# A change to a kernel

A Trainium2 kernel in raw Bass. Each change is traced through the code before it is run; then its result is given, and at the end why.

## The inputs

From the reference program:

~~~python
D_MODEL = 1024
BATCH = 1
SEQ = 256
DEPTH = 2
N_MIXERS = 2
N_HGRN_LAYERS = (DEPTH + 1) // 2
N_DSA_LAYERS = DEPTH // 2
HGRN_EXPAND = 128
HGRN_HEADS = D_MODEL // HGRN_EXPAND
HGRN_DK = HGRN_EXPAND
HGRN_DV = D_MODEL // HGRN_HEADS
HGRN_CHUNK = 32
ATT_HEADS = 16
ATT_HEAD_DIM = D_MODEL // ATT_HEADS
ATT_KV_HEADS = 2
ATT_GROUP = ATT_HEADS // ATT_KV_HEADS
IDX_HEADS = 8
IDX_HEAD_DIM = 64
TOPK_MAX = 256
Q_BLOCK = 128
DSA_SPLITS = (ATT_HEADS * ATT_HEAD_DIM, ATT_KV_HEADS * ATT_HEAD_DIM, ATT_KV_HEADS * ATT_HEAD_DIM,
              IDX_HEADS * IDX_HEAD_DIM, IDX_HEAD_DIM, IDX_HEADS)
DSA_IN_WIDTH = sum(DSA_SPLITS)
REL_BUCKETS = 32
REL_MAX_DIST = 128
D_FF = 2816
CONV_WIDTH = 3
EPS = 1e-6
NEG_BIG = -1e30
TINY = 1e-30
N_EVEN = (DEPTH + 1) // 2
N_ODD = DEPTH // 2
N_NORMS = 6
D_FF_2 = ((8 * D_MODEL // 3 + 127) // 128) * 128
FFN_RES = 0.5
SB_HEADS = 8
SB_HEAD_DIM = 64
SB_WIDTH = SB_HEADS * SB_HEAD_DIM
SB_BLOCK = 128
CONV_CH = D_MODEL // 2
def setup_inputs(seed=0):
    out = dict(first_inputs(seed))
    for name, value in second_inputs(seed + 1).items():
        if name != "x":
            out[name + "_2"] = value
    return out
def setup_inputs(seed=0):
    import zlib
    import numpy as np
    out = dict(_drawn_inputs(seed))
    spreads = {}
    factors = {'gla_b_gate_2': 8.0}
    for name, (base, spread) in spreads.items():
        noise = np.random.default_rng([zlib.crc32(name.encode()), seed]).standard_normal(out[name].shape)
        drawn = base * np.exp(spread * noise) if base else spread * noise
        out[name] = __import__('jax').numpy.asarray(drawn.astype(out[name].dtype))
    for name, factor in factors.items():
        out[name] = (out[name] * factor).astype(out[name].dtype)
    return out
~~~

## The kernel

This version passes the check below. Parts that the changes do not touch are left out, as marked.

~~~python
from contextlib import ExitStack
import math
import numpy as np
import concourse.bass as bass
from concourse import mybir
F32 = mybir.dt.float32
F32R = mybir.dt.float32r
BF16 = mybir.dt.bfloat16
U8 = mybir.dt.uint8
ALU = mybir.AluOpType
ACT = mybir.ActivationFunctionType
AX_X = mybir.AxisListType.X
P = 128
D = 1024
SEQ = 256
NTB = SEQ // P
NK = D // P
FF = 2816
SLAB = 256
NF = FF // SLAB
RING = 4
EPS = 1e-6
NEG_BIG = -1e30
TAKEN = -3e38
TINY = 1e-30
LN_EDGE = 2.0 ** -60
HG_HEADS = 8
GLA_HEADS = 4
ATT_HEADS = 16
IDX_HEADS = 8
TOP_K = 64
SB_HEADS = 8
CONV_TAPS = 31
GATE_RANK = 16
GLA_TAU = 16.0
SOFTPLUS_EDGE = 20.0
CONV_CHUNKS = 4
CONV_BANK, VALUE_BANK = 7, 5
Z_BANK = (0, 1, 2, 3, 2, 3, 4, 6)
TAPS_AHEAD, TAPS_BETWEEN = 64, 8
BUCKETS = 32
MAX_DIST = 128
LEVELS = [1, 2, 4, 8, 16, 32, 64]
DISTS = 3 * P
BIAS_ROWS = 16
WARM_HEADS = 3
EACH = [slice(c, c + 1, 1) for c in range(NK)]
PAIRS = [slice(c, c + 2, 1) for c in range(0, NK, 2)]
HYB_IN = ((2, 6), (3, 8), (2, 0), (3, 2), (0, 7), (1, 9), (2, 1), (3, 3))
GLA_REST = (0, 1, 2, 3)
FIRST_BANK = 2
DSA_QUERIES, DSA_KEYS = ((0, 0), (1, 1), (3, 2), (0, 3)), 2
CROSS_BANK = {HG_HEADS: 4, GLA_HEADS: 5}
WIDE = 2 * SLAB
HALF_K = NK // 2
HGRN_PAIRS = ((0, 1), (2, 3), (0, 1), (2, 3))
GLA_PAIRS = ((3, 0), (1, 2), (3, 0))
# ... lines 58 to 64 stand in the diff
    c = np.zeros((P, ZEROS), np.float32)
    i = np.arange(P)
    row, col = i[:, None], i[None, :]
    c[:, IDENT:IDENT + P] = np.eye(P)
    c[:, CAUSAL:CAUSAL + P] = np.where(col > row, NEG_BIG, 0.0)
    c[:, STRICT:STRICT + P] = np.where(row >= col, -2.0 ** 100, 0.0)
    c[:, TRI:TRI + P] = np.where(row >= col, -1.0, 0.0)
    c[:, ONES:ONES + P] = -1.0
    dist = np.maximum(255 - np.arange(DISTS), 0)
    exact = BUCKETS // 2
    far = np.maximum(dist, exact).astype(np.float32)
    large = exact + (np.log(far / np.float32(exact)) / np.float32(math.log(MAX_DIST / exact))
                     * np.float32(BUCKETS - exact)).astype(np.int32)
    bucket = np.where(dist < exact, dist, np.minimum(large, BUCKETS - 1))
    c[bucket, ONEHOT + np.arange(DISTS)] = 1.0
    masks = np.zeros((P, len(LEVELS), P), np.float32)
    for n, m in enumerate(LEVELS):
        same = row // (2 * m) == col // (2 * m)
        masks[:, n] = same & (row // m % 2 == 0) & (col // m % 2 == 1)
    return c, masks
def group_of(groups, k):
    return next(n for n, g in enumerate(groups) if k in range(NK)[g])
class Tally:
    def __init__(self):
        self.n = {}
    def __call__(self, sem, more=1):
        self.n[sem] = self.n.get(sem, 0) + more
        return self.n[sem]
class Uses:
    def __init__(self):
        self.uses = [0] * RING
        self.dmas = [0] * RING
    def take(self, slot, dmas=1):
        u = self.uses[slot]
        self.uses[slot] += 1
        self.dmas[slot] += 16 * dmas
        return u, self.dmas[slot]
    def skip(self, slot, n):
        self.uses[slot] += n
        self.dmas[slot] += 16 * n
def build(nc, A, out):
    with ExitStack() as ctx:
        def sb(name, shape, dt=F32):
            return ctx.enter_context(nc.sbuf_tensor(name, shape, dt))
        def sem(name):
            return ctx.enter_context(nc.semaphore(name))
        raw = [sb(f"raw{s}", [P, 2048]) for s in range(RING)]
        w_hi = [sb(f"w_hi{s}", [P, 2048], F32R) for s in range(RING)]
        w_lo = [sb(f"w_lo{s}", [P, 2048], F32R) for s in range(RING)]
        h = sb("h", [P, NTB, D])
        x_pair = sb("x_pair", [P, NK, 2, SEQ], F32R)
        x_hi, x_lo = x_pair[:, :, 0, :], x_pair[:, :, 1, :]
        xn = sb("xn", [P, NTB, D])
        g_hi = sb("g_hi", [P, 2, SEQ], F32R)
        g_lo = sb("g_lo", [P, 2, SEQ], F32R)
# ... lines 120 to 124 left out
        ps = ctx.enter_context(nc.psum_tensor("ps", [P, 8, 512], F32))
# ... lines 126 to 205 left out
        xn_ready, turned, x_hi_done, x_ready = sem("xn_ready"), sem("turned"), sem("x_hi_done"), sem("x_ready")
# ... lines 207 to 241 left out
        def raw_cols(s, a=0, n=SLAB):
            return raw[s][:, :].rearrange("p (c n) -> p c n", c=NK)[:, :, a:a + n]
# ... lines 244 to 298 left out
        first_x = words(4096, NK * SEQ).rearrange("p (k t) -> p k t", t=SEQ)
# ... lines 300 to 303 left out
        def turned_chunks(tb, g, base=4):
            a = tb * 2 + g.start % 2
            return ps[:, base + g.start // 2, :].rearrange("p (c t) -> p c t", t=P)[:, a:a + g.stop - g.start, :]
# ... lines 307 to 312 left out
        def _(sp):
# ... lines 314 to 337 left out
            def load_out(w, slots, order):
                for s in order:
                    load(s, [(raw_rows(s), row_slab(w, slots.index(s) * SLAB))])
# ... lines 341 to 407 left out
            load_out(dsa_out, DSA_OUT, DSA_OUT[1:] + DSA_OUT[:1])
# ... lines 409 to 481 left out
        def _(act):
# ... lines 483 to 559 left out
            def split_block(tb, groups, gains, base=4, at={}):
                before = want(turned, NK // 2) - NK // 2
                for g, gain in zip(groups, gains):
                    if g.start in at:
                        at[g.start]()
                    act.wait_ge(turned, before + (g.stop + 1) // 2)
                    act.activation(block_chunks(x_hi, tb, g), turned_chunks(tb, g, base), ACT.Copy, scale=gain).then_inc(x_hi_done, 1)
            def split_normed(tb, name, i, at={}):
                split_block(tb, EACH, [col(name, i * NK + c) for c in range(NK)], 4, at)
# ... lines 569 to 698 left out
            want(turned, NK)
            for g in PAIRS:
# ... lines 701 to 705 left out
            def linear_attention(H, values, gates, groups, gains):
# ... lines 707 to 723 left out
                for tb in range(NTB):
                    split_block(tb, groups, gains)
# ... lines 726 to 743 left out
            linear_attention(HG_HEADS, two, two, PAIRS, [col("hgrn_gate_norm")] * 4)
# ... lines 745 to 764 left out
                high_part(c_, 0)
                square_h(1, updates)
                high_part(c_, 1)
                split_normed(1, *norm)
                if gain is not None:
                    fetch_gain(gain)
                ffn(conv, f_conv, f)
            normed_ffn(0, ("ffn_norm", 0), 1, conv=True)
            want(half_done, 4)
            want(y_half, 4 * NTB)
            square_h(0, 2)
            split_normed(0, "attn_norm", 1)
            square_h(1, 2)
            split_normed(1, "attn_norm", 1)
            high_one(2)
            high_one(3)
            for s in range(RING):
                made[s] += 1
            for s in range(RING):
                high_one(s, 4 if s == DSA_KEYS else 1)
            dsa = dsa_views()
            def index_relu(bank):
                act.wait_ge(ix_dots, bank + 1)
                act.activation(dsa["relu"][:, bank, :], ps[:, bank % 4, :], ACT.Relu).then_inc(ix_relu, 1)
            q_words = words(0, 2048).rearrange("p (s n) -> p s n", s=RING)
            for bank in range(4):
                index_relu(bank)
            evacuate(0, q_words[:, 0, :])
            for bank in range(4, 6):
                index_relu(bank)
            high_one(0)
            evacuate(1, q_words[:, 1, :])
            high_one(1)
            act.wait_ge(ix_acc, NTB * IDX_HEADS)
            act.wait_ge(slab_used[DSA_KEYS], ring.uses[DSA_KEYS] + 1)
            for j in range(2):
                half = slice(64 * j, 64 * j + 64)
                ins = act.activation(dsa["k"][half, :, j, :], ps[half, 4 + DSA_KEYS, :].rearrange("p (g t) -> p g t", t=SEQ),
                                     ACT.Copy, scale=-64 ** -0.5)
            ins.then_inc(proj_free[DSA_KEYS], 1)
            made[DSA_KEYS] += 1
            high_one(2)
            evacuate(3, q_words[:, 2, :])
            preload(ACT.Exp)
            high_one(3)
            UNITS = NTB * ATT_HEADS
            def exps(n):
                S = (n // ATT_HEADS + 1) * P
                act.wait_ge(at_max, n + 1)
                logit = dsa["a"][:, n // 2 % 3, n % 2, 0:S]
                act.activation(logit, logit, ACT.Exp, scale=-1.0,
                               bias=dsa["att_min"][:, n:n + 1], accum_out=dsa["att_sum"][:, n:n + 1]).then_inc(at_exp, 1)
            for n in range(UNITS):
                if n == 4:
                    evacuate(0, q_words[:, 3, :])
                exps(n)
# ... lines 821 to 827 stand in the diff
            square_when(0, 2 * 3 + 1)
            square_when(0, 2 * 3 + 2)
            split_normed(0, "norm_g_2", 0, {2: lambda: square_part(1, 0, 2 * 3 + 3), 4: lambda: square_part(1, 1, 2 * 3 + 3),
                                            6: lambda: root_of_sum(1)})
            square_when(1, 2 * 3 + 4)
            split_normed(1, "norm_g_2", 0)
            fetch_gain(A["norm_g_2"][0, 1])
            ffn(False, 0, 2)
            updates = 6
            for l in range(2):
                last = FFN_SLOTS[2 + 2 * l][1]
                square_product(0, last, True)
                square_h(0, updates)
                product_half(1, last, True, 0)
                split_normed(0, "norm_g_2", l * 6 + 2,
                             {2: lambda: product_half(1, last, True, 1), 4: lambda: root_of_sum(1)})
                if l == 0:
                    high_one(2)
                square_h(1, updates)
                split_normed(1, "norm_g_2", l * 6 + 2)
                if l == 1:
                    high_one(2)
                high_one(3)
                fetch_gain(A["norm_g_2"][l, 3])
                if l == 0:
                    hyb = hyb_views()
                    def sigmoid_gate(s, half):
                        evacuate(s, hyb["gate"][:, half, :, :].rearrange("p c t -> p (c t)"), func=ACT.Sigmoid, bank=5 + half)
                    def attended_high(b):
                        act.wait_ge(sb_pv, 4 * b + 4)
                        act.activation(x_hi[:, 2 * b:2 * b + 2, :], ps[:, VALUE_BANK, :].rearrange("p (c t) -> p c t", t=SEQ), ACT.Copy)\
                            .then_inc(x_hi_done, 1)
                    def softplus_logs(pair, pairs=1):
                        heads = range(2 * pair, 2 * (pair + pairs))
                        for hd in heads:
                            act.wait_ge(sb_min, hd + 1)
                            logs = hyb["l"][:, hd % 4, :]
                            link(act.activation(logs, logs, ACT.Exp))
                        for hd in heads:
                            logs = hyb["l"][:, hd % 4, :]
                            act.activation(logs, logs, ACT.Ln, bias=1.0).then_inc(sb_ln, 1)
                    def stick_weights(pair):
                        for hd in (2 * pair, 2 * pair + 1):
                            act.wait_ge(sb_rest, hd + 1)
                            if hd >= 4:
                                act.wait_ge(sb_pv, hd - 3)
                            act.activation(hyb["w"][:, hd % 4, :], ps[:, Z_BANK[hd], 0:3 * P], ACT.Exp).then_inc(sb_w, 1)
                    made[2] += 1
                    high_one(2)
                    sigmoid_gate(3, 0)
                    high_one(3)
                    high_one(0)
                    evacuate_pair((0, 1), hyb["v"], banks=(0, 1))
                    high_one(1)
                    evacuate(2, words(0, 512), bank=6)
                    high_one(2)
# ... lines 884 to 919 left out
                else:
# ... lines 921 to 942 left out
                    linear_attention(GLA_HEADS, [(GLA_PAIRS[0], 2)], [(GLA_PAIRS[1], 0), (GLA_PAIRS[2], 2)], EACH,
                                     [col("gla_norm_g_2", c % 2) for c in range(NK)])
# ... lines 945 to 955 left out
        def _(dve):
# ... lines 957 to 990 left out
            def split_block(tb, groups, gains, base=4, at={}):
                for g, gain in zip(groups, gains):
                    if g.start in at:
                        at[g.start]()
                    if g.start % 2 == 0:
                        dve.wait_ge(x_hi_done, want(x_hi_done, 2 // (g.stop - g.start)))
                    dve.scalar_tensor_tensor(block_chunks(x_lo, tb, g), turned_chunks(tb, g, base), gain,
                                             block_chunks(x_hi, tb, g).bitcast(F32), ALU.mult, ALU.subtract).then_inc(x_ready, 1)
            def split_normed(tb, name, i, at={}):
                split_block(tb, EACH, [col(name, i * NK + c) for c in range(NK)], 4, at)
            def whole_first(k):
                dve.wait_ge(turned, NK // 2 + k // 2 + 1)
# ... lines 1003 to 1008 left out
            def scaled_block(tb, between=lambda: None):
# ... lines 1010 to 1012 left out
                for half in range(2):
                    at = slice(half * 512, half * 512 + 512)
                    dve.tensor_scalar(xn[:, tb, at], h[:, tb, at], r, None, ALU.mult).then_inc(xn_ready, 1)
# ... lines 1016 to 1246 left out
            def linear_attention(la, H, dv, groups, gains, value_lows, elsewhere, low_after, last_lows=()):
# ... lines 1248 to 1250 left out
                base = want(la_factors, 0)
# ... lines 1252 to 1269 left out
                def next_level(n, g):
                    m = LEVELS[n]
                    dve.wait_ge(la_factors, base + 2 * n + g + 1)
# ... lines 1273 to 1293 left out
                for g in range(2):
                    dve.wait_ge(la_factors, base + g + 1)
# ... lines 1296 to 1317 left out
                for tb in range(NTB):
# ... lines 1319 to 1327 left out
                    else:
                        split_block(0, groups, gains)
                    for hd in range(H):
# ... lines 1331 to 1334 left out
                        if hd % (H // 2) == H // 2 - 1:
                            ins.then_inc(xn_ready, 1)
                for s in last_lows:
                    low_one(s)
                split_block(1, groups, gains)
# ... lines 1340 to 1356 left out
            for k in range(NK):
                whole_first(k)
            for g in PAIRS:
# ... lines 1360 to 1367 left out
            lb_col = cols[:, row_of["hgrn_lower_bounds"]:row_of["hgrn_lower_bounds"] + NK]
# ... lines 1369 to 1397 left out
            linear_attention(la, HG_HEADS, P, PAIRS, [col("hgrn_gate_norm")] * 4, [3], [0] * RING,
# ... lines 1399 to 1431 left out
                    r = dsa["relu"][:, bank, at * S:at * S + S]
                    if hd == 0:
                        dve.tensor_scalar(score, r, w, None, ALU.mult).then_inc(ix_acc, 1)
                    else:
                        dve.wait_ge(ix_acc, tb * IDX_HEADS + hd)
                        dve.scalar_tensor_tensor(score, r, w, score, ALU.mult, ALU.add).then_inc(ix_acc, 1)
            low_one(0)
            dve.wait_ge(ix_acc, NTB * IDX_HEADS)
            for tb in range(NTB):
                S = (tb + 1) * P
                score = dsa["score"][:, tb, 0:S]
                diag = dsa["score"][:, tb, S - P:S]
                link(dve.tensor_tensor(diag, diag, const[:, CAUSAL:CAUSAL + P], ALU.add))
                rest, src = dsa["rest"][:, 0:S], score
                for _ in range(TOP_K // 8):
                    link(dve.max(top8, src))
                    link(dve.match_replace(rest, top8, src, TAKEN))
                    src = rest
                mask = dsa["mask"][:, tb, 0:S]
                link(dve.tensor_scalar(mask, rest, TAKEN, -NEG_BIG, ALU.is_gt, ALU.mult))
                diag = dsa["mask"][:, tb, S - P:S]
                dve.tensor_tensor(diag, diag, const[:, CAUSAL:CAUSAL + P], ALU.subtract).then_inc(at_mask, 1)
            UNITS = NTB * ATT_HEADS
            def logits(n):
                tb, hd = divmod(n, ATT_HEADS)
                S = (tb + 1) * P
                pair, j = divmod(n, 2)
                dve.wait_ge(at_bias, 4 * tb + hd // 4 + 1)
                dve.wait_ge(at_qk, pair + 1)
                if pair >= 3:
                    dve.wait_ge(at_tr, pair - 2)
                bias = bias_x[:, hd, :] if tb else dsa["bias_0"][:, hd, :]
                dve.tensor_tensor_reduce(dsa["a"][:, pair % 3, j, 0:S], ps[:, AT_BANKS[pair % 2][j], 0:S], bias, 1.0, 3.0e38,
                                         ALU.add, ALU.min,
                                         dsa["att_min"][:, n:n + 1]).then_inc(at_max, 1)
            def copy_turned(pair):
                S = (pair // (ATT_HEADS // 2) + 1) * P
                dve.wait_ge(at_tr, pair + 1)
                if pair >= 2:
                    dve.wait_ge(at_pv, pair - 1)
                dve.tensor_copy(dsa["pt"][:, pair % 2, 0:2 * S], ps[:, TURNED_BANK + pair % 2, 0:2 * S]).then_inc(at_pt, 1)
            def normalise(tb):
                a, z = tb * ATT_HEADS, (tb + 1) * ATT_HEADS
                dve.wait_ge(at_exp, z)
                link(dve.reciprocal(dsa["att_inv"][:, a:z], dsa["att_sum"][:, a:z]))
                dve.wait_ge(at_pv, z // 2)
                for half in range(2):
                    inv = dsa["att_inv"][:, a + 8 * half:a + 8 * half + 8].unsqueeze(2).broadcast_to([P, 8, 64])
                    dve.tensor_tensor(xn[:, tb, half * 512:half * 512 + 512].rearrange("p (h d) -> p h d", d=64),
                                      flat(4 + half).rearrange("p (h d) -> p h d", d=64), inv, ALU.mult).then_inc(xn_ready, 1)
            for pair in range(UNITS // 2 + 2):
                if pair < UNITS // 2:
                    logits(2 * pair)
                    logits(2 * pair + 1)
                if pair == ATT_HEADS // 2 + 3:
# ... lines 1487 to 1496 stand in the diff
            last = FFN_SLOTS[1][1]
            add_block(0, last)
            low_part(FFN_SLOTS[1][3], 0)
            dve.wait_ge(gain_in, want(gain_in, 16))
            final_block(0)
            scaled_block(0, lambda: low_part(FFN_SLOTS[1][3], 1))
            add_half(1, last, 0)
            def second_eps():
                add_eps(1, EPS)
            split_normed(0, "norm_g_2", 0, {2: lambda: add_half(1, last, 1), 4: second_eps, 5: lambda: final_half(1, 0),
                                            6: lambda: final_half(1, 1)})
            scaled_block(1)
            split_normed(1, "norm_g_2", 0)
            for l in range(2):
                ffn(False, 0, 2 + 2 * l)
                after_ffn(2 + 2 * l, ("norm_g_2", l * 6 + 2), True, 2 if l == 0 else None)
                if l == 0:
                    hyb = hyb_views()
                    pad = CONV_TAPS - 1
                    dve.memset(hyb["pad"][:, :, 0:pad], 0.0)
                    for s, n in enumerate((2, 2, 3)):
                        lows.skip(s, n)
                    def gated_half(half, u_slot, gate_slot):
                        for s in (u_slot, gate_slot):
                            used[s] += 1
                            made[s] += 1
                        dve.wait_ge(slab_used[u_slot], used[u_slot] + 1)
                        dve.wait_ge(proj_free[gate_slot], made[gate_slot] + 1)
                        dve.tensor_tensor(hyb["pad"][:, 2 * half:2 * half + 2, pad:pad + SEQ],
                                          ps[:, 4 + half, :].rearrange("p (c t) -> p c t", t=SEQ), hyb["gate"][:, half, :, :],
                                          ALU.mult)\
                            .then_inc(proj_free[u_slot], 1)
                        dve.wait_ge(proj_free[u_slot], made[u_slot] + 1)
                    last_tap = {}
                    taps = [(k, 2 * half + c) for half in range(2) for k in range(CONV_TAPS) for c in range(2)]
                    def convolve(n):
                        for _ in range(n):
                            if not taps:
                                return
                            k, c = taps.pop(0)
                            src, w = hyb["pad"][:, c, k:k + SEQ], col("conv_dw_w_2", k * 4 + c)
                            total = ps[:, CONV_BANK, c % 2 * SEQ:c % 2 * SEQ + SEQ]
                            dst = hyb["co"][:, c, :] if k == CONV_TAPS - 1 else total
                            before = last_tap.get(c % 2)
                            last_tap[c % 2] = want(cv_tap)
                            if before is not None:
                                dve.wait_ge(cv_tap, before)
                            if k == 0:
                                dve.tensor_scalar(dst, src, w, col("conv_dw_b_2", c), ALU.mult, ALU.add).then_inc(cv_tap, 1)
                            else:
                                dve.scalar_tensor_tensor(dst, src, w, total, ALU.mult, ALU.add).then_inc(cv_tap, 1)
                    def stick_bound(hd):
                        dve.wait_ge(sb_z, hd + 1)
                        if hd >= 4:
                            dve.wait_ge(sb_sp, hd - 3)
# ... lines 1552 to 1611 left out
                else:
# ... lines 1613 to 1637 left out
                    linear_attention(la, GLA_HEADS, SLAB, EACH, [col("gla_norm_g_2", c % 2) for c in range(NK)], [], [0] * RING,
# ... lines 1639 to 1650 left out
        def _(pe):
# ... lines 1652 to 1661 left out
            def features(s, bank, a, n, at, fresh=None):
                for k in range(NK):
                    if fresh is not None:
                        pe.wait_ge(x_ready, fresh + max(k + 1, 2 * (bank - 4) + 2))
                    ins = three(ps[0:n, bank, at:at + SEQ], weights(s, k * SLAB + a, n), acts(k), k == 0, k == NK - 1)
                return ins
            def tokens(s, bank, a, n, at, blocks=range(NTB), fresh=None, before_end=None):
                for tb in blocks:
                    for k in range(NK):
                        if before_end is not None and k == NK - 2:
# ... lines 1672 to 1674 left out
                        ins = three(ps[:, bank, at + tb * n:at + tb * n + n], acts(k, tb * P, P), weights(s, k * SLAB + a, n),
                                    k == 0, k == NK - 1)
# ... lines 1677 to 1679 left out
                return features(s, 4 + s, P, P, SEQ)
            def project_four(how, n, fresh=None):
                with pe.Fori(0, n) as i:
                    for s in range(RING):
                        pe.wait_ge(slab_ready[s], i + (used[s] + 2))
                        pe.wait_ge(proj_free[s], i + (made[s] + 1))
                        (how(s) if s or fresh is None else how(s, fresh)).then_inc(slab_used[s], 1)
                for s in range(RING):
                    used[s] += n
                    made[s] += n
            def begin(s):
                pe.wait_ge(slab_ready[s], used[s] + 2)
                pe.wait_ge(proj_free[s], made[s] + 1)
                used[s] += 1
                made[s] += 1
            def project(how, s):
                begin(s)
                how(s).then_inc(slab_used[s], 1)
            def tokens_wide(s, bank, tb, part, fresh=None, turn_at=None):
                for kk in range(HALF_K):
                    k = part * HALF_K + kk
                    if fresh is not None:
                        pe.wait_ge(x_ready, fresh + k + 1)
                    if k == turn_at:
                        turn_block(1)
                    ins = three(ps[:, bank, :], acts(k, tb * P, P), weights(s, kk * WIDE, WIDE), k == 0, k == NK - 1)
                return ins
            def token_part(pair, part, tb, fresh=None, banks=None, turn_at=None):
                s = pair[part]
                if tb == 0:
                    pe.wait_ge(slab_ready[s], used[s] + 2)
                    if part == 0:
                        for q in pair:
                            pe.wait_ge(proj_free[q], made[q] + 1)
                    used[s] += 1
                    made[s] += 1
                ins = tokens_wide(s, 4 + pair[tb] if banks is None else banks[tb], tb, part, fresh, turn_at)
                if tb == NTB - 1:
                    ins.then_inc(slab_used[s], 1)
            def all_copied():
                for s in range(RING):
                    pe.wait_ge(proj_free[s], made[s] + 1)
            def x_new(n=NK):
                return want(x_ready, n) - n
            def x_split(n=NK):
                pe.wait_ge(x_ready, want(x_ready, n))
            def keep_warm(n, bank=7):
                z = zeros.bitcast(BF16)
                for _ in range(n):
                    pe.matmul(ps[:, bank, :], z[:, 0:P], z[:, 0:512], start=True, stop=True, skip_group_check=True)
            def turn_block(tb, base=4):
                for c in range(NK):
                    if c % 4 == 0:
                        pe.wait_ge(xn_ready, want(xn_ready))
                    at = tb * SEQ + c % 2 * P
# ... lines 1735 to 1741 stand in the diff
                        at[tb, k]()
                    if tb == 0 and kk == 0:
                        pe.wait_ge(slab_ready[s], used[s] + 2)
# ... lines 1745 to 1754 stand in the diff
            def project_out(slots, need, at={}, ks=range(NK)):
                for tb in range(NTB):
                    project_block(slots, need, tb, ks, at)
                for s in slots[ks.start // 2:ks.stop // 2]:
                    used[s] += 1
            def turn_after(tb, split):
                pe.wait_ge(x_ready, split)
                turn_block(tb)
            def project_out_turned(slots, groups, warm):
                base = [x_new(len(groups)), x_new(len(groups)), x_new(0)]
                turn_block(0)
                keep_warm(warm, 0)
                project_out(slots, lambda tb, k: base[tb] + group_of(groups, k) + 1,
                            {(0, 4): lambda: turn_after(1, base[1]), (1, 5): lambda: turn_after(0, base[2])})
            def ffn(f, late=False, before_end=lambda: None):
                a, b_, c_, d = FFN_SLOTS[f]
                q0, s0, conv = f * NF, sums_before(f), f < 2
                x0, x1 = x_new(), x_new()
                def turn_tokens(tb):
                    pe.wait_ge(tok_copied, 2 * f + tb + 1)
                    for b in range(2):
                        for g in range(2):
                            c = g * SLAB + b * P
                            ins = pe.transpose(ps[:, 4 + b, g * SEQ + tb * P:g * SEQ + tb * P + P], ff_tok[:, tb, c:c + P], ident)
                        if tb == NTB - 1:
                            ins.then_inc(tok_turned, 1)
                def up_one(after_first):
                    pe.wait_ge(slab_ready[c_], used[c_] + 2)
                    for b in range(2):
                        ins = features(c_, 6 + b, b * P, P, 0)
                        if b == 0:
                            after_first()
                    ins.then_inc(slab_used[c_], 1)
                    pe.wait_ge(slab_ready[d], used[d] + 2)
                    features(d, 6, 0, P, SEQ).then_inc(up_half, 1)
                    features(d, 7, P, P, SEQ).then_inc(slab_used[d], 1)
                def high_sums(s, bank, a):
                    for k in range(NK):
                        at = k * SLAB + a
                        pe.matmul(ps[:, bank, :], w_hi[s][:, at:at + P], x_pair[:, k, :, :].rearrange("p x t -> p (x t)"),
                                  start=k == 0, stop=False, skip_group_check=True)
                def low_sums(s, bank, a):
                    for k in range(NK):
                        at = k * SLAB + a
                        ins = pe.matmul(ps[:, bank, 0:SEQ], w_lo[s][:, at:at + P], x_hi[:, k, :], start=False, stop=k == NK - 1,
                                        skip_group_check=True)
                    return ins
                def up_in_place():
                    pe.wait_ge(slab_ready[c_], used[c_] + NF)
                    for b in range(2):
                        pe.wait_ge(part_sum[0][b], s0 + NF - 2)
                        ins = features(c_, 4 + b, b * P, P, 0)
                    ins.then_inc(slab_used[c_], 1)
                    pe.wait_ge(slab_ready[d], used[d] + NF)
                    features(d, 4, 0, P, SEQ).then_inc(up_half, 1)
# ... lines 1810 to 1835 left out
                turn_at = NK - 1 if late else NK - 2
# ... lines 1837 to 1882 left out
            def linear_attention(la, H, dv, rest, first, later=None):
# ... lines 1884 to 1938 left out
                keep_warm(8)
# ... lines 1940 to 1951 left out
                keep_warm(WARM_HEADS)
# ... lines 1953 to 1960 left out
            keep_warm(3)
            turn_block(0)
            turn_block(1)
# ... lines 1964 to 1966 left out
            for b in range(2):
                for k in range(NK):
                    pe.wait_ge(x_whole, k + 1)
                    at = k * SLAB + b * P
                    ins = pe.matmul(ps[:, FIRST_BANK, b * SEQ:b * SEQ + SEQ], raw[0][:, at:at + P], first_x[:, k, :],
                                    start=k == 0, stop=k == NK - 1, skip_group_check=True)
            ins.then_inc(slab_used[0], 1)
            x_split(len(PAIRS))
# ... lines 1975 to 1986 left out
            project_out_turned(HGRN_OUT, PAIRS, 7)
            ffn(0, False, lambda: turn_block(0))
            x0, x1 = x_new(), x_new()
            begin(0)
            tokens(0, 0, 0, IDX_HEADS + P, 0, [0], x0)
            turn_block(1)
            tokens(0, 0, 0, IDX_HEADS + P, 0, [1], x1).then_inc(slab_used[0], 1)
            begin(1)
# ... lines 1995 to 2013 left out
            begin(0)
# ... lines 2015 to 2017 left out
            index_dots(0)
            index_dots(1)
            features(0, 4, P, P, SEQ).then_inc(slab_used[0], 1)
            index_dots(2)
            for s in (1, 2, 3):
                project(feature_slab, s)
            for s in (0, DSA_KEYS):
                pe.wait_ge(proj_free[s], made[s] + 1)
            pe.wait_ge(ix_relu, 6)
            UNITS = NTB * ATT_HEADS
            PAIRS_IN_BLOCK = ATT_HEADS // 2
            def queries_keys(pair):
                tb, c = divmod(pair, PAIRS_IN_BLOCK)
                S = (tb + 1) * P
                if pair >= 2:
                    pe.wait_ge(at_max, 2 * (pair - 1))
                for j in range(2):
                    rows_of = slice(64 * j, 64 * j + 64)
                    ins = pe.matmul(ps[:, AT_BANKS[pair % 2][j], 0:S], dsa["q"][rows_of, c, tb * P:tb * P + P],
                                    dsa["k"][rows_of, c // (PAIRS_IN_BLOCK // 2), j, 0:S], start=True, stop=True,
                                    skip_group_check=True)
                ins.then_inc(at_qk, 1)
            def turn_probs(pair):
                tb = pair // PAIRS_IN_BLOCK
                if pair >= 2:
                    pe.wait_ge(at_pt, pair - 1)
                for j in range(2):
                    pe.wait_ge(at_exp, 2 * pair + j + 1)
                    for sb_ in range(tb + 1):
                        at = (j * (tb + 1) + sb_) * P
                        ins = pe.transpose(ps[:, TURNED_BANK + pair % 2, at:at + P], dsa["a"][:, pair % 3, j, sb_ * P:sb_ * P + P], ident)
                ins.then_inc(at_tr, 1)
            def values(pair):
                tb, c = divmod(pair, PAIRS_IN_BLOCK)
                if pair == 0:
                    pe.wait_ge(proj_free[0], made[0] + 1)
                pe.wait_ge(at_pt, pair + 1)
                kv = c // (PAIRS_IN_BLOCK // 2) * 64
                if pair == PAIRS_IN_BLOCK:
                    pe.wait_ge(xn_ready, turned_blocks + 2)
                for j in range(2):
                    hd = 2 * c + j
                    o = ps[:, 4 + hd // 8, hd % 8 * 64:hd % 8 * 64 + 64]
                    for sb_ in range(tb + 1):
                        at = (j * (tb + 1) + sb_) * P
                        ins = pe.matmul(o, dsa["pt"][:, pair % 2, at:at + P], dsa["v"][:, sb_, kv:kv + 64],
                                        start=sb_ == 0, stop=sb_ == tb, skip_group_check=True)
                ins.then_inc(at_pv, 1)
            turned_blocks = want(xn_ready, 0)
            queries_keys(0)
            queries_keys(1)
            project(feature_slab, 0)
            for s in range(1, RING):
                pe.wait_ge(proj_free[s], made[s] + 1)
            for pair in range(UNITS // 2 + 3):
                if 0 < pair < UNITS // 2 - 1:
# ... lines 2074 to 2084 stand in the diff
            for l in range(2):
                turn_block(0)
                if l == 0:
                    hyb = hyb_views()
                    x0, x1 = x_new(), x_new()
                    def slab_into(bank, s, fresh=None):
                        begin(s)
                        features(s, bank, 0, P, 0, fresh)
                        features(s, bank, P, P, SEQ).then_inc(slab_used[s], 1)
                    for part in range(2):
                        token_part((0, 1), part, 0, x0, (0, 1), NK - 1)
                    slab_into(4, 2, x1)
                    slab_into(5, 3)
                    for part in range(2):
                        token_part((0, 1), part, 1, None, (0, 1))
                    slab_into(6, 2)
                    slab_into(4, 3)
                    def stick_logits(pair):
                        queries, keys, banks = [], [], []
                        for hd in (2 * pair, 2 * pair + 1):
                            a = hd % 2 * 64
                            queries.append(hyb["q"][a:a + 64, pair, :])
                            keys.append(hyb["k"][a:a + 64, pair, :])
                            banks.append(ps[:, Z_BANK[hd], :])
                        if pair >= 2:
                            pe.wait_ge(sb_w, 2 * pair - 2)
                        for q, k, bank in zip(queries, keys, banks):
                            pe.matmul(bank[:, 0:SEQ], k[:, 0:P], q, start=True, stop=False, skip_group_check=True)
                        for q, k, bank in zip(queries, keys, banks):
                            pe.matmul(bank[:, SEQ:SEQ + P], k[:, P:SEQ], q[:, P:SEQ], start=False, stop=False, skip_group_check=True)
                        for bank in banks:
                            diagonal = bank.rearrange("p (b t) -> p b t", b=2)[:, :, 0:P]
                            pe.matmul(diagonal, as_bf16(IDENT, P), as_bf16(STRICT, P).unsqueeze(1).broadcast_to([P, 2, P]),
                                      start=False, stop=False, skip_group_check=True).then_inc(sb_z, 1)
                    def stick_rest(hd):
                        pe.wait_ge(sb_sp, hd + 1)
                        bank, sp_ = ps[:, Z_BANK[hd], :], hyb["sp"][:, hd % 4, :]
                        tri, minus = const[:, TRI:TRI + P], const[:, ONES:ONES + P]
                        pe.matmul(bank[:, 0:SEQ], tri, sp_[:, 0:SEQ], start=False, stop=False, skip_group_check=True)
                        pe.matmul(bank[:, P:SEQ], minus, sp_[:, SEQ:3 * P], start=False, stop=False, skip_group_check=True)
                        pe.matmul(bank[:, SEQ:3 * P], tri, sp_[:, SEQ:3 * P], start=False, stop=True, skip_group_check=True)\
                            .then_inc(sb_rest, 1)
                    def stick_values(pair):
                        pe.wait_ge(sb_w, 2 * pair + 2)
                        both = (2 * pair, 2 * pair + 1)
                        def out_of(hd):
                            a = hd % 2 * 64
                            return ps[a:a + 64, VALUE_BANK, pair % 2 * SEQ:pair % 2 * SEQ + SEQ]
                        for hd in both:
                            pe.matmul(out_of(hd), v_of(hyb, 0, hd, 64), hyb["w"][:, hd % 4, 0:SEQ], start=True, stop=False,
                                      skip_group_check=True)
                        for hd in both:
                            pe.matmul(out_of(hd)[:, P:SEQ], v_of(hyb, 1, hd, 64), hyb["w"][:, hd % 4, SEQ:3 * P], start=False,
                                      stop=True, skip_group_check=True).then_inc(sb_pv, 1)
                    def conv_turned():
                        pe.wait_ge(cv_tap, CONV_CHUNKS * CONV_TAPS)
# ... lines 2141 to 2165 left out
                    base = x_new(6)
                    def attended_out(tb, half):
                        project_block(HYB_OUT, lambda tb, k: base + k // 2 + 1, tb, range(2 * half, 2 * half + 2))
# ... lines 2169 to 2186 left out
                    keep_warm(8, 4)
                    project_out(HYB_OUT, lambda tb, k: base + k - 1, ks=range(4, NK))
                    turn_after(0, base + 6)
                else:
                    la = gla_views()
                    x0, x1 = x_new(), x_new()
                    for part in range(2):
                        token_part((0, 1), part, 0, x0, (0, 1), NK - 1)
# ... lines 2195 to 2211 left out
                    project_out_turned(GLA_OUT, EACH, 9)
                ffn(3 + 2 * l, l == 0)
                if l == 0:
                    turn_block(0)
# ... lines 2216 to 2235 left out
~~~

## The check

Each version is built for the chip and then run in the instruction-level simulator with its race detector on. The run must end, and the outputs must be finite and agree with the reference within bounds. A version can fail by a data race, a semaphore race, a deadlock, NaN or inf, wrong values, a read of memory that it has not written, or a refusal by the build. The simulator fills memory that was never written with NaN and refuses most reads of bytes that still belong to an earlier tile. The race detector takes semaphore waits and drains, with what follows from them, as order. Queue order serves between TensorE's matmuls and transposes, except in the row-tile case below; on another engine it does not order a compute instruction's write after an earlier compute instruction's read, whatever the distance. It also counts as data races, when nothing orders them, two engines on one PSUM bank and 32-partition quadrant, reads included; two matmuls from different row tiles of one tiling mode into one bank and quadrant; and two Pool instructions in which different Q7 cores both read or both write the same 16 partitions, the cores being counted from each operand's start partition. A wait on an engine's compute instruction covers its earlier compute instructions. Most reads of SBUF or PSUM bytes last written under another tensor's name are refused, padding included.

## Change 1, to the kernel above

~~~diff
--- before.py
+++ after.py
@@ -58,7 +58,7 @@
 NEXT_PIECES = (2, 2, 1, 2, 1)
 HGRN_OUT, DSA_OUT, HYB_OUT, GLA_OUT = (2, 3, 0, 1), (0, 1, 2, 3), (0, 1, 2, 3), (1, 2, 3, 0)
 FFN_SLOTS = [(2, 3, 0, 1), (0, 1, 2, 3), (2, 3, 0, 1), (0, 1, 2, 3), (2, 3, 0, 1), (1, 2, 3, 0)]
-AT_BANKS, TURNED_BANK = ((0, 1), (2, 3)), 6
+AT_BANKS, HEADS_BANK, TURNED_BANK = ((0, 1), (2, 3)), (0, 4), 6
 IDENT, CAUSAL, STRICT, TRI, ONES, ONEHOT, ZEROS = 0, 128, 256, 384, 512, 640, 1024
 CONST_COLS = ZEROS + 512
 def shape_constants():
@@ -821,7 +821,7 @@
                 if n == UNITS // 2:
                     high_one(0)
             for tb in range(NTB):
-                split_block(tb, PAIRS, [1.0] * 4)
+                split_block(tb, PAIRS, [1.0] * 4, HEADS_BANK[tb])
             preload(ACT.Sqrt)
             fetch_gain(A["final_norm"])
             normed_ffn(1, ("ffn_norm", 1), 3, conv=True, f_conv=1)
@@ -1487,10 +1487,10 @@
                     normalise(0)
                 if pair >= 2:
                     copy_turned(pair - 2)
+            split_block(0, PAIRS, [1.0] * 4, HEADS_BANK[0])
             normalise(1)
             lows_elsewhere([1, 1, 1, 1])
-            for tb in range(NTB):
-                split_block(tb, PAIRS, [1.0] * 4)
+            split_block(1, PAIRS, [1.0] * 4, HEADS_BANK[1])
             out_used()
             residual_ffn(1, ("ffn_norm", 1), DSA_OUT)
             ffn(True, 1, 1)
@@ -1735,7 +1735,7 @@
                     ins = pe.transpose(ps[:, base + c // 2, at:at + P], xn[:, tb, c * P:c * P + P], ident)
                     if c % 2 == 1:
                         ins.then_inc(turned, 1)
-            def project_block(slots, need, tb, ks, at={}):
+            def project_block(slots, need, tb, ks, at={}, begin=0, end=NK - 1):
                 for k in ks:
                     s, kk = slots[k // 2], k % 2
                     if (tb, k) in at:
@@ -1745,10 +1745,10 @@
                     pe.wait_ge(x_ready, need(tb, k))
                     for half in range(2):
                         ins = three(ps[:, 2 * tb + half, :], acts(k, tb * P, P), weights(s, kk * D + half * 512, 512),
-                                    k == 0, k == NK - 1)
-                        if k == NK - 1 and half == 0:
+                                    k == begin, k == end)
+                        if k == end and half == 0:
                             ins.then_inc(y_half, 1)
-                    if tb == 0 and k == NK - 1:
+                    if tb == 0 and k == end:
                         ins.then_inc(half_done, 1)
                     if tb == NTB - 1 and kk == 1:
                         ins.then_inc(slab_used[s], 1)
@@ -2074,11 +2074,17 @@
                     queries_keys(pair + 1)
                 if 1 <= pair < UNITS // 2 + 1:
                     turn_probs(pair - 1)
+                if pair == UNITS // 2:
+                    turn_block(0, HEADS_BANK[0])
                 if pair >= 3:
                     values(pair - 3)
-            keep_warm(6)
-            pe.wait_ge(xn_ready, turned_blocks + 4)
-            project_out_turned(DSA_OUT, PAIRS, 2)
+            base = x_new(2 * len(PAIRS))
+            def heads_split(tb, k):
+                return base + tb * len(PAIRS) + k // 2 + 1
+            project_block(DSA_OUT, heads_split, 0, (2, 3, 4, 5, 6, 7, 0, 1), {(0, 6): lambda: turn_after(1, base + len(PAIRS))}, 2, 1)
+            project_block(DSA_OUT, heads_split, 1, range(NK), {(1, 5): lambda: turn_after(0, base + 2 * len(PAIRS))})
+            for s in DSA_OUT:
+                used[s] += 1
             ffn(1)
             turn_block(0)
             ffn(2, True)
~~~

### Trace

1. Hunks in order.
 - Constants: adds `HEADS_BANK = (0, 4)`.
 - ACT: block 0 of the heads is split from bank base 0, block 1 from base 4.
 - DVE: `split_block(0, ...)` moves ahead of `normalise(1)`; `split_block(1, ...)` stays after `lows_elsewhere`.
 - PE `project_block`: gains `begin` and `end` in place of the fixed 0 and NK - 1; touches start/stop, `y_half` and `half_done`.
 - PE attention loop: `turn_block(0, HEADS_BANK[0])` is issued at pair 16. After the loop `keep_warm(6)`, `pe.wait_ge(xn_ready, turned_blocks + 4)` and `project_out_turned` go, and two `project_block` calls come in.

2. Is the early `turn_block(0, 0)` safe in banks 0 to 3? UNITS is 32, so pairs run 0 to 15. `queries_keys(14)` fills banks 0, 1 and `queries_keys(15)` fills banks 2, 3. DVE reads them in `logits`, ending with `at_max` 32. At pair 16 the PE first runs `turn_probs(15)`, which waits for `at_exp` 31 and 32. `exps(31)` waited for `at_max` 32, so every reader of those banks is done. Values go to banks 4, 5 and turned probabilities to 6, 7, so they are disjoint from this block. The question closes at `pe.wait_ge(at_exp, 2 * pair + j + 1)`.

3. Is `xn` block 0 ready? `normalise(0)` runs in DVE iteration 11 and adds two to `xn_ready`. `turn_block` waits turned_blocks + 1 at c = 0 and turned_blocks + 2 at c = 4. Chunks 0 to 3 lie in half 0, chunks 4 to 7 in half 1, so data is ready.

4. Can this order deadlock? DVE iteration 17 runs `copy_turned(15)`, which needs `at_tr` 16 and `at_pv` 14. `values(13)` comes at PE pair 16, after `turn_block(0, 0)`, and needs `at_pt` 14 only. Then DVE `split_block(0)` needs `x_hi_done` from ACT, which needs `turned`, already issued, and follows `exps(31)`. `normalise(1)` needs `at_pv` 16 from `values(15)` at pair 18, whose `at_pt` 16 precedes the split. No cycle appears.

5. Do the bank columns match? PE writes bank 0 + c // 2 at columns c % 2 * 128. `turned_chunks(0, g, 0)` reads bank g.start // 2, chunks 0 and 1. These agree. ACT waits turned before + 1, 2, 3, 4 and DVE follows each ACT group through `x_hi_done`, so no two engines share a bank. The x_hi and x_lo destinations were last read by `project(feature_slab, 0)`, ahead of the loop on the PE. Whether a DSA view overlaps them is in omitted lines.

6. Does the block 0 projection overwrite turned data? It writes banks 0 and 1, starting with k = 2. `heads_split(0, 2)` is base + 2, so DVE groups 0 and 1 (banks 0 and 1) are done, and ACT's reads of them before that. Banks 2 and 3 are untouched until block 1, whose first need is base + 5. `begin` = 2 gives the start flag to the first k, `end` = 1 gives the stop flag to the last. `y_half` rises twice in the pair of blocks and `half_done` once in block 0, as DVE and ACT expect. Slab waits occur at k = 2, 4, 6, 0, one per slot 1, 2, 3, 0. `used` rises once per slot. Counts of x_ready are base + 1 to base + 8, the same eight as the old three bases.

7. What went with the removed wait? Turned_blocks + 4 held the PE until both halves of `normalise(1)` had completed. Now the first PE instructions that touch banks 4 to 7 are in `turn_after(1, base + 4)`, called at (0, 6). It waits `x_ready` base + 4, set by `split_block(0)`, which DVE issues before `normalise(1)`; this says nothing about normalise.

8. Running `turn_block(1)` with base 4:
 - c = 0: waits `xn_ready` turned_blocks + 3, that is, half 0 of `normalise(1)`. That instruction read bank 4, so writes by c = 0, 1 to bank 4 are ordered.
 - c = 2: `c % 4 == 0` is false, so no wait. The output is `ps[:, 4 + 1, 256:384]`, in bank 5.
 - c = 3: bank 5, columns 384 to 511, no wait.
 - c = 4: waits turned_blocks + 4, only now covering half 1.
 Half 1 of `normalise(1)` reads `flat(4 + half)`, bank 5, all 512 columns of heads 8 to 15. It is the very next DVE instruction after the one giving turned_blocks + 3. Its completion is signalled only by turned_blocks + 4.

9. Could another wait order it? Between the loop and c = 2 the PE waits on x_ready up to base + 4, `slab_ready[1]` and `slab_ready[2]` at used + 2, and xn_ready + 3. The high parts come from ACT's `high_one(1)`, `high_one(2)`, before the exps. Low parts: the DVE prints `lows_elsewhere([1, 1, 1, 1])`, not `low_one`; its body is left out, but the name and the `lows.skip` bookkeeping say another engine makes them. If DVE itself made them there, after `normalise(1)`, that wait would close the race; the printed name speaks against it. `values(15)` only waited `at_pt` 16, before the read.

10. The overlap is on the same bytes: columns 256 to 511 of bank 5, heads 12 to 15 of block 1. It is also a bank and quadrant conflict. The Trainium skill's PSUM page says a TensorE write and a VectorE read in one bank and quadrant at once raise a collision and can return wrong data. Block 0 had no such issue, since banks 0 to 3 hold no attention output.

11. Remaining places. Banks 6 and 7 at c = 4 to 7: `copy_turned(15)` finished before `values(15)` through `at_pt` 16. `turn_after(0, base + 8)` at (1, 5) writes banks 4 to 7 after all of split block 1, as x_ready base + 8 shows. The dropped `keep_warm` calls affected only clock state and bank 7 or bank 0 scratch.

12. Weighing. Indices, flags and counts hold, and no deadlock is visible. The one fault is the lost turned_blocks + 4 wait: the PE transposes of chunks 2 and 3 into bank 5 are unordered with the DVE read of bank 5 in `normalise(1)` half 1. It stands on every schedule for a detector that works from waits. The forecast is a data race, with the unseen `lows_elsewhere` as the only reservation.

Verdict before the run: it fails with a data race (chance of passing: 6 in 100).

### Result

The version failed with a data race.

~~~text
PsumBankConflict: PSUM bank conflict (core 0): PE WRITE(ps) and the earlier DVE READ(ps) both use PSUM bank 5, partitions 0-31, and nothing orders them: the earlier instruction is DVE instruction #570 and engine PE is only synchronized with DVE instructions through #569.
Prior Instruction I-3392 : DVE TensorTensor out=[dt.float32@xn_set+1536:[[2048, 128], [1, 512]]] in=[dt.float32@ps_set+2560:[[4096, 128], [1, 512]], dt.float32@arena_set+4216:[[16384, 128], [1, 8], [0, 64]]] op=AluOpType.mult  update:S[xn_ready]++1
Current Instruction I-7520 :  PE Matmult out=[dt.float32@ps_set+2816:[[4096, 128], [1, 128]]] in=[dt.float32@const_set:[[1536, 128], [1, 128]], dt.float32@xn_set+1280:[[2048, 128], [1, 128]]] start_tensor_calc=True stop_tensor_calc=True is_transpose=True tile_size=(128, 128) tile_position=(0, 0) 
~~~

## Trying a fix

Step 8 found this fault: I-7520 is the c = 2 transpose (xn+1280, ps+2816, bank 5), and I-3392, DVE #570, is half 1 of `normalise(1)`; #569 is half 0. The repair must restore the `turned_blocks + 4` wait directly before `turn_block(1)`, keeping the early projection.

~~~diff
--- before.py
+++ after.py
@@ -2082,5 +2082,8 @@
             def heads_split(tb, k):
                 return base + tb * len(PAIRS) + k // 2 + 1
-            project_block(DSA_OUT, heads_split, 0, (2, 3, 4, 5, 6, 7, 0, 1), {(0, 6): lambda: turn_after(1, base + len(PAIRS))}, 2, 1)
+            def turn_second():
+                pe.wait_ge(xn_ready, turned_blocks + 4)
+                turn_after(1, base + len(PAIRS))
+            project_block(DSA_OUT, heads_split, 0, (2, 3, 4, 5, 6, 7, 0, 1), {(0, 6): turn_second}, 2, 1)
             project_block(DSA_OUT, heads_split, 1, range(NK), {(1, 5): lambda: turn_after(0, base + 2 * len(PAIRS))})
             for s in DSA_OUT:
~~~

`turned_blocks + 4` is given only by half 1 of `normalise(1)`, so every transpose of block 1 follows the DVE reads of banks 4 and 5. No cycle arises: `normalise(1)` needs `at_exp` 32 and `at_pv` 16, both due to earlier PE work, and no count changes. The remaining risk is a later fault the first one hid, such as an overlap of a DSA view with `x_pair` or a slab order in left-out lines; it looks small. Chance of passing: 88 in 100.

The patched version passed the check.

The run confirms that the wait cures the fault; the patched version was not run on a chip. It gives up a small overlap: the transposes at c = 0 and c = 1 write bank 4, which half 0 alone frees. A wait in `turn_block` at c = 2 would keep it.

## Why change 1 failed

The PSUM page of the Trainium skill gives the rule: a TensorE write and a VectorE read of one bank and quadrant must be kept apart by a semaphore. Before the change, `pe.wait_ge(xn_ready, turned_blocks + 4)` after the loop did this for both banks. A run on a chip could give wrong values: that page says such a collision raises an error and returns wrong reads, and here the overwritten columns are also being read.

The trace in hindsight. Step 8 decided it, together with step 7, which found that `x_ready` base + 4 says nothing about `normalise(1)`.

Step 9 rested on left-out lines: it read the name `lows_elsewhere` as saying that another engine makes the low parts. The message settles that doubt, since the PE was synchronised with DVE only through #569.

Step 5 left open whether a DSA view overlaps the split's destinations. The patched version keeps that early split and is clean in the simulator, which settles it for the checker only. The same pass bears out steps 2, 4 and 6 on banks 0 to 3, the absence of a cycle and the rotated k order.

To carry over. When a blanket semaphore wait before a PSUM reuse is removed, match each later write, bank by bank, to the wait that covers that bank's last reader. A wait placed every fourth chunk does not cover a reader of the second bank whose increment comes one later.
